# A change to a kernel

A Trainium2 kernel in raw Bass. Each change is traced through the code before it is run; then its result is given, and at the end why.

## The inputs

From the reference program:

~~~python
D_MODEL = 1024
BATCH = 1
SEQ = 256
DEPTH = 2
N_MEM = 256
N_MIXERS = 2
D_MIX = D_MODEL
ML_HEADS = 4
ML_HEAD_DIM = 192
ML_WIDTH = ML_HEADS * ML_HEAD_DIM
ML_CHUNK = 64
RG_WIDTH = 768
RG_BLOCKS = 8
RG_BLOCK_DIM = RG_WIDTH // RG_BLOCKS
RG_CONV = 4
RG_C = 8.0
XA_HEADS = 4
XA_HEAD_DIM = 64
XA_WIDTH = XA_HEADS * XA_HEAD_DIM
PEER_HEADS = 8
PEER_KEYS = 128
PEER_EXPERTS = PEER_KEYS * PEER_KEYS
PEER_HALF = 128
PEER_QDIM = 2 * PEER_HALF
PEER_TOPK = 16
PEER_TOK_BLOCK = 128
DN_ALPHA = (2 * DEPTH) ** 0.25
DN_BETA = (8 * DEPTH) ** -0.25
LN_EPS = 1e-5
N_A = (DEPTH + 1) // 2
N_B = DEPTH // 2
ML_IN = 4 * ML_WIDTH + 2 * ML_HEADS + XA_WIDTH
RG_IN = 2 * RG_WIDTH + XA_WIDTH
N_MIXERS_2 = 4
D_FF = 2816
EPS = 1e-6
S5_GROUP = 16
S5_GROUPS = D_MODEL // S5_GROUP
S5_STATE = 64
DT_MIN = 1e-3
DT_MAX = 1e-1
CONV_W = 31
GM_CHUNK = 128
GM_E = 2 * D_MODEL
GM_HEADS = 8
HEAD_DIM = 64
AT_HEADS = D_MODEL // HEAD_DIM
PATTERNS = ((128, 1), (512, 4), (2048, 16))
BLOCK = 128
def setup_inputs(seed=0):
    out = dict(first_inputs(seed))
    for name, value in second_inputs(seed + 1).items():
        if name != "x":
            out[name + "_2"] = value
    return out
def setup_inputs(seed=0):
    import zlib
    import numpy as np
    out = dict(_drawn_inputs(seed))
    spreads = {}
    factors = {'mlstm_norm_g': 8.0,
     'rglru_conv_b': 5.814,
     'rglru_b_a': 43.955,
     'rglru_b_x': 24.697,
     'peer_w_q': 5.595,
     'peer_subkeys': 5.583,
     'peer_u': 6.181,
     'peer_v': 5.592,
     's5_a_re_2': 200.0,
     's5_b_glu_2': 8.0,
     'cv_b_in_2': 8.0,
     'cv_dw_b_2': 5.117,
     'cv_ln_b_2': 8.0,
     'cv_b_out_2': 6.207,
     's5_a_im_2': 26.712,
     's5_log_dt_2': 28.576,
     's5_b_re_2': 37.168,
     's5_b_im_2': 36.848,
     's5_c_re_2': 37.264,
     's5_c_im_2': 37.32}
    for name, (base, spread) in spreads.items():
        noise = np.random.default_rng([zlib.crc32(name.encode()), seed]).standard_normal(out[name].shape)
        drawn = base * np.exp(spread * noise) if base else spread * noise
        out[name] = __import__('jax').numpy.asarray(drawn.astype(out[name].dtype))
    for name, factor in factors.items():
        out[name] = (out[name] * factor).astype(out[name].dtype)
    return out
~~~

## The kernel

This version passes the check below. Parts that the changes do not touch are left out, as marked.

~~~python
from contextlib import ExitStack
import numpy as np
import concourse.bass as bass
from concourse import mybir
ACT = mybir.ActivationFunctionType
ALU = mybir.AluOpType
AX = mybir.AxisListType.X
F32 = mybir.dt.float32
F32R = mybir.dt.float32r
U32 = mybir.dt.uint32
P = 128
S = 256
TT = S // P
D = 1024
KD = D // P
# ... lines 16 to 29 left out
PR_HEADS, PR_K = 8, 16
# ... lines 31 to 34 left out
CV_TAPS = 31
NEG = -3.0e38
ROUND = 12582912.0
# ... lines 38 to 46 stand in the diff
ARENA = 26000
class Steps:
    def __init__(self, who, found):
        self.who, self.found, self.n = who, found, 0
    def step(self, label=None):
        self.n += 1
        if label is not None:
            self.found[label] = (self.who, self.n)
        return 1
def weight_plan(A):
    plan = []
    def columns(name, w, c0, n, p=P):
        plan.append((name, w.rearrange("(k p) n -> p k n", p=p)[:, :, c0:c0 + n], p, w.shape[0] // p, n))
    def rows(name, w, r0, k, p=P):
        plan.append((name, w[r0:r0 + k * p, :].rearrange("(k p) n -> p k n", p=p), p, k, w.shape[1]))
    def mix_out(i, p_main, k_main):
        w = A["w_out"][i]
# ... lines 64 to 72 stand in the diff
    def ffn(l, s):
        for c in range(FF_T // 2):
            columns(f"w1.{l}{s}.{c}", A["ffn_w1_2"][l, s // 2], 256 * c, 256)
# ... lines 76 to 81 left out
    memory(0, 1)
    w = A["mlstm_w_in"][0]
    columns("m.gx", w, 4 * ML_W, 2 * ML_HEADS + XA_W)
# ... lines 85 to 91 stand in the diff
            plan.append((f"r.xq{c}.{t}", w[2 * P * c:2 * P * c + 2 * P, RG_W:2 * RG_W + XA_W].rearrange("(k p) n -> p k n", p=P), P, 2, RG_W + XA_W))
    def gates(t, a, b):
        for c in range(a, b):
            plan.append((f"r.g{c}.{t}", w[2 * P * c:2 * P * c + 2 * P, 0:RG_W].rearrange("(k p) n -> p k n", p=P), P, 2, RG_W))
    def outputs(t):
        for c in range(4):
            rows(f"wout1.{t}.{c}", A["w_out"][1], 256 * c, 2)
    def heads(*names):
        for name in names:
            columns(f"wq1.{name}", A["peer_w_q"][1], 256 * int(name[0]), 256)
    inputs(0, 0, 4)
# ... lines 103 to 116 stand in the diff
            for c in range(4):
                columns(f"s.in{c}", A["s5_w_in_2"][0], 256 * c, 256)
            for c in range(4):
# ... lines 120 to 122 left out
        else:
            for c in range(4):
                columns(f"c.a{c}", A["cv_w_in_2"][0], 256 * c, 256)
                columns(f"c.g{c}", A["cv_w_in_2"][0], D + 256 * c, 256)
            for c in range(4):
# ... lines 128 to 134 stand in the diff
    for name in names:
        if name in HOMES:
            continue
# ... lines 138 to 168 left out
def build(nc, A, out, known):
# ... lines 170 to 177 left out
    with ctx:
        base = {}
        def sb(name, shape, dt=F32):
            base[name] = -(-nc.sbuf_base // 32) * 32
            return ctx.enter_context(nc.sbuf_tensor(name, shape, dt))
        def over(name, which, at, *shape):
            return nc.alloc_sbuf_tensor_at(name, [P, *shape], F32R, offset=base[which] + 4 * at)
# ... lines 185 to 191 stand in the diff
        def by(label):
            who, n = known[label] if known is not None else ("pe_steps", 1)
            return sems[who], n
        def count_of(label):
            return by(label)[1]
        def landed(name, label):
            n = found.get(("count", name), 0) + 16
            found[("count", name)] = n
            found[label] = (name, n)
            return 16
        ring = sb("ring", [P, RING, SLOT])
        x_tok = sb("x_tok", [P, TT, D])
        x_fm = sb("x_fm", [P, KD, S])
# ... lines 205 to 219 left out
        acc = ctx.enter_context(nc.psum_tensor("acc", [P, 2 * TT, 512], F32))
        def area(at, *shape):
# ... lines 222 to 224 left out
            if len(shape) == 2:
                v = v.rearrange("p (a b) -> p a b", b=shape[1])
            elif len(shape) == 3:
                v = v.rearrange("p (a b c) -> p a b c", b=shape[1], c=shape[2])
            elif len(shape) == 4:
                v = v.rearrange("p (a b c d) -> p a b c d", b=shape[1], c=shape[2], d=shape[3])
# ... lines 231 to 234 left out
        TE = Steps("pe_steps", found)
        AC = Steps("act_steps", found)
        VE = Steps("dve_steps", found)
        PO = Steps("pool_steps", found)
        act, dve, pool, pe = nc.scalar, nc.vector, nc.gpsimd, nc.tensor
        engine_of = {"pe_steps": pe, "act_steps": act, "dve_steps": dve, "pool_steps": pool}
        tile_bank, last_in, banks, next_bank = {}, [None] * BANKS, list(range(BANKS)), [0]
        def open_tile(name):
            b = banks[next_bank[0]]
            if last_in[b] is not None:
                pe.wait_ge(*by("read " + last_in[b]))
            last_in[b], tile_bank[name], next_bank[0] = name, b, (next_bank[0] + 1) % len(banks)
            return ps[:, b, :]
        def use_banks(*which):
            banks[:] = which
            next_bank[0] = 0
        def tile_of(e, name):
            engine_of[e.who].wait_ge(pe_steps, count_of("tile " + name))
# ... lines 253 to 258 stand in the diff
            return ring[0:p, slot, 0:k * n].rearrange("p (k n) -> p k n", k=k)
        def mm(o, l, r, first, last):
            return pe.matmul(o, l, r, start=first, stop=last)
# ... lines 262 to 268 left out
        def act_split(name):
            slot, fill, _ = ring_at[name]
            last = hi_at[name][2]
            if last is not None:
                act.wait_ge(pe_steps, count_of("used " + last))
            act.wait_ge(sems[f"weights{slot}"], 16 * fill)
            act.copy(parts(name)[0], flat(name, ring, slot)).then_inc(act_steps, AC.step("hi " + name))
        def dve_split(name):
# ... lines 277 to 279 left out
            dve.wait_ge(sems[f"weights{slot}"], 16 * fill)
# ... lines 281 to 295 left out
        def row(name, e):
            i = rows_at[name]
            engine_of[e.who].wait_ge(sems[f"rows{i % ROWS}"], 16 * (i // ROWS + 1))
            return rowb[:, i % ROWS, :]
        def pe_transposes(name, src, n_tiles=KD):
            for c in range(n_tiles // 2):
                o = open_tile(f"{name}.{c}")
                for k in range(2):
                    for t in range(TT):
                        i = pe.transpose(o[:, 256 * k + 128 * t:256 * k + 128 * t + 128],
# ... lines 306 to 316 stand in the diff
            o = open_tile(name)
            for t in range(TT):
                for k in range(KD):
                    i = mm(o[:, n * t:n * t + n], lhs[:, k, 128 * t:128 * t + 128], w[:, k, 0:n], k == 0, k == KD - 1)
            i.then_inc(pe_steps, TE.step(f"tile {name}"))
        def release(name):
            found[f"used {name}"] = (TE.who, TE.n)
# ... lines 324 to 327 left out
        def pe_into_acc(name, names, lhs, between):
            n_all = sum(chunks[chunk_at[c]][3] for c in names)
            for t in range(TT):
                at = 0
                for c in names:
                    w = chunk(c, TE)
                    for k in range(w.shape[1]):
                        if t and at in between:
                            between[at]()
                        for half in range(2):
                            i = mm(acc_half(t, half), lhs(at)[:, tokens_of(t)], w[:, k, 512 * half:512 * half + 512], at == 0, at == n_all - 1)
# ... lines 339 to 342 left out
                    elif c == names[-1]:
# ... lines 344 to 349 left out
        def pe_attention_scores(i, q, heads):
            pe.wait_ge(act_steps, count_of(f"xq{i} ready"))
# ... lines 352 to 432 left out
        def dve_ln_centred(t, g):
            dve.scalar_tensor_tensor(x_tok[:, t, :], x_tok[:, t, :], ln_ag[:, t, 0:1], row(g, VE), ALU.subtract, ALU.mult).then_inc(
                dve_steps, VE.step(f"row {g}"))
        def dve_ln_scaled(t, b, label):
            dve.scalar_tensor_tensor(x_tok[:, t, :], x_tok[:, t, :], ln_std[:, t:t + 1], row(b, VE), ALU.mult, ALU.add).then_inc(
# ... lines 438 to 456 left out
        def dve_peer_ln(i, t, part):
# ... lines 458 to 466 left out
            elif part == 1:
# ... lines 468 to 471 left out
                dve.tensor_scalar(ln_std[:, t:t + 1], ln_ag[:, t, 1:2], LN_EPS, None, ALU.add).then_inc(dve_steps, VE.step(f"var peer{i}.{t}"))
            elif part == 2:
                dve_ln_centred(t, g)
            else:
                dve.wait_ge(act_steps, count_of(f"std peer{i}.{t}"))
# ... lines 477 to 489 left out
        def x_transposed(name, e, out_of, scale=None, func=None):
            for c in range(KD // 2):
# ... lines 492 to 495 left out
                if scale is None:
                    dst = out_of[:, 2 * c:2 * c + 2, :].rearrange("p a b -> p (a b)")
                    ins = act.copy(dst, o) if e is AC else dve.tensor_copy(dst, o)
                    ins.then_inc(sems[e.who], e.step(f"read {name}.{c}"))
                else:
                    for k in range(2):
                        dst, sc = out_of[:, 2 * c + k, :], scale[:, 2 * c + k:2 * c + k + 1]
                        if e is AC:
# ... lines 504 to 506 left out
                        ins.then_inc(sems[e.who], e.step(f"read {name}.{c}"))
        def wait_transposed(e, name):
            for c in range(KD // 2):
                engine_of[e.who].wait_ge(*by(f"read {name}.{c}"))
# ... lines 511 to 515 left out
        def sp_inputs():
            nc.sync.dma_start(mem_tok, A["mem"][0].rearrange("(t p) d -> p t d", p=P)).then_inc(memory, landed("memory", "mem loaded"))
        def home_of(name):
            where = sc[:, :, PR_HEADS * PR_KEYS:] if name == "wq0.4" else rowb[:, 0:ROWS:ROWS - 1, :]
            return where.rearrange("p a (k n) -> p a k n", k=4)
        def sp_weights():
            for i, (name, src, p, k, n) in enumerate(chunks):
                if i == 2:
                    nc.sync.dma_start(x_tok[:, :, :], A["x"][0].rearrange("(t p) d -> p t d", p=P)).then_inc(tokens, landed("tokens", "x loaded"))
                    nc.sync.wait_ge(memory, count_of("mem loaded"))
                if name == "wq0.4":
                    nc.sync.wait_ge(pe_steps, count_of("tile xo0.1"))
# ... lines 528 to 537 stand in the diff
                    nc.sync.wait_ge(pe_steps, count_of(f"v used {HELD[name]}"))
                if last is not None:
                    nc.sync.wait_ge(pe_steps, count_of("used " + last))
                if name == "r.ai":
                    nc.sync.wait_ge(dve_steps, count_of("gate blocks cleared"))
                    for gate, w in enumerate((A["rglru_w_a"][0], A["rglru_w_x"][0])):
                        blocks = ring[:, slot, 896 * gate:896 * gate + 896].rearrange("p (a c) -> p a c", a=2)
                        for pair, pieces in ((blocks, GATE_PIECES), (gate_corners[:, 2 * gate:2 * gate + 2, :], GATE_CORNERS)):
                            for b, r0, r1, c0, c1, row_at, col_at in pieces:
                                nc.sync.dma_start(pair[row_at:row_at + r1 - r0, :, col_at:col_at + c1 - c0],
                                                  w[b::4, r0:r1, c0:c1].rearrange("g i j -> i g j")).then_inc(
                                    sems["gate_blocks"], landed("gate_blocks", "gate blocks loaded"))
                    continue
                nc.sync.dma_start(ring[0:p, slot, 0:k * n].rearrange("p (k n) -> p k n", k=k), src).then_inc(sems[f"weights{slot}"], landed(f"weights{slot}", f"chunk {name}"))
# ... lines 552 to 581 left out
        def act_param_loads(loads):
            for dst, src in loads:
                act.dma_start(dst, src).then_inc(params, landed("params", "params loaded"))
# ... lines 585 to 750 left out
        def wait_transposed_n(e, name, n):
            for c in range(n // 2):
                engine_of[e.who].wait_ge(act_steps, count_of(f"read {name}.{c}"))
        def act_mlstm():
            o = tile_of(AC, "m.xq")
            act.copy(xq0.rearrange("p a b -> p (a b)"), o).then_inc(act_steps, AC.step("read m.xq"))
# ... lines 757 to 800 left out
        def dve_mlstm():
# ... lines 802 to 887 left out
            for t in range(TT):
                dve.tensor_tensor(h_tok[:, t, :], h_tok[:, t, :], g, ALU.mult).then_inc(dve_steps, VE.step("row mnorm"))
# ... lines 890 to 905 left out
        def small(at, slots, *shape):
            n = int(np.prod(shape))
            return [area(at + n * s, *shape) for s in range(slots)]
# ... lines 909 to 913 left out
        ex, dots, gel, coef = small(22968, 2, PR_K), small(23000, 2, PR_K), small(23032, 2, PR_K), small(23064, 2, PR_K)
        nmx, sm = small(23096, 2, 1), small(23098, 2, 1)
        NJ = TT * PR_HEADS
# ... lines 917 to 927 stand in the diff
            return J // NJ, J % NJ // PR_HEADS, J % PR_HEADS
        def token_row_banks(i, t):
# ... lines 930 to 934 left out
        def scores(i, o, h, ts):
            for t in ts:
                for half in range(2):
                    ins = mm(o[:, 256 * (t - ts[0]) + 128 * half:256 * (t - ts[0]) + 128 * half + 128],
                             qT[:, h % 2, half, tokens_of(t)], skT[:, 2 * i + half, :], True, True)
            return ins
        def pe_head_of_tile(i, h, t):
            w = chunk(f"wq{i}.{h}", TE)
            wait_features(f"xp{i}", t)
            o = open_tile(f"pq{i}.{h}.{t}")
            for half in range(2):
                for k in range(KD):
                    ins = mm(o[:, P * half:P * half + P], w[:, k, P * half:P * half + P], x_fm[:, k, tokens_of(t)], k == 0, k == KD - 1)
# ... lines 948 to 950 left out
            scores(i, o, h, (t,)).then_inc(pe_steps, TE.step(f"tile ps{i}.{h}.{t}"))
        def pe_query(i, h, t, w):
# ... lines 953 to 959 stand in the diff
            o = open_tile(f"ps{i}.{h}.{t}")
            scores(i, o, h, (t,)).then_inc(pe_steps, TE.step(f"tile ps{i}.{h}.{t}"))
# ... lines 962 to 978 stand in the diff
                o = open_tile(f"ps0.{h}")
                scores(0, o, h, range(TT)).then_inc(pe_steps, TE.step(f"tile ps0.{h}"))
# ... lines 981 to 988 left out
                    use_banks(2, 3)
            if J == 1 and k == 12:
# ... lines 991 to 1007 stand in the diff
            elif (j, k) == (10, 9):
                pe_tile_attention(t)
            elif j == 11 and k in (0, 2, 4, 6):
                pe_mix_piece(t, k // 2)
            elif (j, k) == (11, 11):
                pe_tokens("xp1", t)
        def pe_second_heads(J, k):
            for name, at, k_query, k_scores in HEADS:
# ... lines 1016 to 1018 left out
                if k == k_query:
                    w = chunk(f"wq1.{head_chunk(name)}", TE)
                    if name == "0.0":
                        wait_features("xp1", 0)
                    if name == "6":
                        wait_features("xp1", 1)
                    if t:
# ... lines 1026 to 1032 stand in the diff
                elif k == k_scores:
                    pe.wait_ge(act_steps, count_of(f"read pq1.{h}"))
                    o = open_tile(f"ps1.{h}")
                    scores(1, o, h, range(TT)).then_inc(pe_steps, TE.step(f"tile ps1.{h}"))
        def pe_peers():
# ... lines 1038 to 1042 left out
            release("wq0.0")
            for J in range(STEPS):
                i, t, h = place_of(J)
                if J and h == 0:
                    pe.wait_ge(dve_steps, count_of(f"u used {PR_K * J - 1}"))
                for k in range(PR_K):
# ... lines 1049 to 1061 left out
                    pe.wait_ge(sems[f"v_rows{g % V_SLOTS}"], 16 * (g // V_SLOTS + 1))
# ... lines 1063 to 1065 left out
                    ins.then_inc(pe_steps, TE.step(f"v used {g}"))
# ... lines 1067 to 1078 left out
        def act_recurrent(t, j):
            if j == 8:
                if t == 0:
# ... lines 1082 to 1090 stand in the diff
                act_decays(t)
                act_tile_turned(t)
                act_factor(t)
                act_tile_attention(t)
            elif j == 11:
# ... lines 1096 to 1098 left out
        def act_peers():
# ... lines 1100 to 1103 left out
            def read_head_of_tile(i, h, t):
                o = tile_of(AC, f"pq{i}.{h}.{t}")
                act.copy(qT[:, h % 2, :, tokens_of(t)], o[:, 0:256].rearrange("p (a n) -> p a n", a=2)).then_inc(act_steps, AC.step(f"read pq{i}.{h}.{t}"))
# ... lines 1107 to 1129 left out
            for J in range(STEPS):
                b = J % 2
                for k in range(PR_K):
# ... lines 1133 to 1143 left out
                    if J:
                        act.wait_ge(pe_steps, count_of(f"v used {PR_K * (J - 1) + k}"))
# ... lines 1146 to 1177 left out
        def dve_select(J):
# ... lines 1179 to 1208 left out
            if J >= 4:
                dve.wait_ge(pe_steps, count_of(f"v used {PR_K * (J - 4) + PR_K - 1}"))
# ... lines 1211 to 1214 left out
        def act_x_row(i, t):
# ... lines 1216 to 1223 left out
            for half in range(2):
                act.copy(x_row(i, t)[:, 512 * half:512 * half + 512], x_tok[:, t, 512 * half:512 * half + 512]).then_inc(act_steps, AC.step(f"x row {i}.{t}"))
        def dve_dots(J, k0, k1):
# ... lines 1227 to 1230 left out
            if k0 == 0 and h == 0:
                dve.wait_ge(act_steps, count_of(f"x row {i}.{t}"))
            for k in range(k0, k1):
                g = PR_K * J + k
                dve.wait_ge(sems[f"u_rows{g % U_SLOTS}"], 16 * (g // U_SLOTS + 1))
                r = u_ring[:, g % U_SLOTS, :]
                dve.tensor_tensor_reduce(r, r, x_row(i, t), 1.0, 0.0, ALU.mult, ALU.add, dots[b][:, k:k + 1]).then_inc(dve_steps, VE.step(f"u used {g}"))
            found[f"dots {J}{coef_part(J, k1 - 1)[1]}"] = (VE.who, VE.n)
        def dve_coef(J, k=0):
# ... lines 1240 to 1251 left out
        def dve_value_rows():
            J = STEPS - 1
            dve.wait_ge(act_steps, count_of("x scaled"))
            for k in range(DVE_FROM, PR_K):
                g = PR_K * J + k
                dve.wait_ge(sems[f"v_rows{g % V_SLOTS}"], 16 * (g // V_SLOTS + 1))
                dve.scalar_tensor_tensor(x_tok[:, 1, :], v_ring[:, g % V_SLOTS, :], coef[J % 2][:, k:k + 1], x_tok[:, 1, :],
                                         ALU.mult, ALU.add).then_inc(dve_steps, VE.step(f"v used {g}"))
                dve.wait_ge(dve_steps, VE.n)
        def dve_recurrent(t, j, at):
            if j == 9 and at in (4, 8):
                dve_peer_ln(0, t, at // 2 - 2)
                dve_peer_ln(0, t, at // 2 - 1)
            elif j == 10 and at in (4, 6, 8):
                if t == 0 and at == 4:
# ... lines 1267 to 1276 stand in the diff
            elif (j, at) == (11, 12):
                dve_recurrent_input(t)
                dve_recurrent_scan(t)
                dve_recurrent_out(t)
            elif (j, at) == (12, 8):
                dve_mix_ln(1, t)
        def dve_peers():
# ... lines 1284 to 1286 left out
            def between(J, at):
# ... lines 1288 to 1293 left out
                second = J - NJ - PR_HEADS
# ... lines 1295 to 1332 left out
        def pool_peers():
            def gather(J, k, ring_, sem_, slots, used, table):
                g = PR_K * J + k
                if g >= slots:
                    pool.wait_ge(*by(f"{used} used {g - slots}"))
                pool.indirect_dma_start(ring_[:, g % slots, :], None, table,
                                                  bass.IndirectOffsetOnAxis(ix[J % 4][:, k:k + 1].bitcast(U32), 0),
                                                  element_offset=0).then_inc(sems[f"{sem_}{g % slots}"], landed(f"{sem_}{g % slots}", f"{sem_} {g}"))
# ... lines 1341 to 1354 left out
            for J in range(STEPS + 1):
                if J == 2:
                    pool_rows(5, 7)
# ... lines 1358 to 1364 stand in the diff
                for k in range(PR_K):
                    if J < STEPS:
                        gather(J, k, u_ring, "u_rows", U_SLOTS, "u", u_table)
# ... lines 1368 to 1375 left out
        def i_g_of(t):
            return x_fm[:, 0:RG_K, tokens_of(t)]
# ... lines 1378 to 1381 left out
        def factor_of(t):
            return mix_fm[:, 0:RG_K, tokens_of(1 - t)]
        def xq_of(t):
            return mix_fm[:, RG_K:KD, tokens_of(1 - t)]
# ... lines 1386 to 1390 left out
        def pe_input_piece(t, c):
            w = chunk(f"r.xq{c}.0" if c < 3 else f"r.xq{c}.{t}", TE)
            if c == 0:
                wait_features("xrt", t)
                pe.wait_ge(dve_steps, count_of(f"acc peer0.{t} read"))
            for k in range(2):
                for n in range(KD):
                    i = mm(acc_half(t, n // 4)[:, P * (n % 4):P * (n % 4) + P], w[:, k, P * n:P * n + P], x_fm[:, 2 * c + k, tokens_of(t)],
                           c == 0 and k == 0 and n % 4 == 0, c == 3 and k == 1 and n % 4 == 3)
            i.then_inc(pe_steps, TE.step())
            found[f"tile r.xq.{t}"] = (TE.who, TE.n)
            if t or c == 3:
                found["used " + (f"r.xq{c}.0" if c < 3 else f"r.xq{c}.{t}")] = (TE.who, TE.n)
        def pe_gate_piece(t, c):
# ... lines 1405 to 1412 left out
            i.then_inc(pe_steps, TE.step(f"used r.g{c}.{t}"))
            found[f"tile r.g.{t}"] = (TE.who, TE.n)
        def pe_gate_pair(t, pair):
            if t == 0 and pair == 0:
                pe.wait_ge(sems["gate_blocks"], count_of("gate blocks loaded"))
            xc = xc_of(t)
            blocks = ring[:, ring_at["r.ai"][0], 0:4 * 448].rearrange("p (g c) -> p g c", g=4)
            tile = open_tile(f"r.ri{pair}.{t}")
            low, high = slice(0, 64), slice(64, P)
            for m in (pair, pair + 3):
                half, k = m // 3, m % 3
                for b in range(3 * half, 3 * half + (2, 3, 3)[k]):
                    pe.wait_ge(dve_steps, count_of(f"xc {b}.{t}"))
                for gate in range(2):
                    at = 256 * half + P * gate
                    g, out_ = 2 * gate + half, tile[:, at:at + P]
                    own, x_own = blocks[:, g, P * k:P * k + P], xc[:, m, :]
                    if k == 1:
                        mm(out_[low, :], blocks[high, g, 384:448], xc[high, m - 1, :], True, False)
                        mm(out_[high, :], blocks[low, g, 384:448], xc[low, m + 1, :], True, False)
                        i = mm(out_, own, x_own, False, True)
                    else:
                        part, x_next = (low, xc[low, m + 1, :]) if k == 0 else (high, xc[high, m - 1, :])
                        mm(out_, own, x_own, True, False)
                        i = mm(out_, gate_corners[part, g, :], x_next, False, True)
            i.then_inc(pe_steps, TE.step(f"tile r.ri{pair}.{t}"))
        def pe_tile_scores(t, side):
            pe.wait_ge(act_steps, count_of(f"read r.q.{t}"))
            pe.wait_ge(act_steps, count_of("kv1 ready"))
            o = open_tile(f"xs1.{t}.{side}")
            rows = slice(64 * side, 64 * side + 64)
            for pair in range(2):
                i = mm(o[:, 256 * pair:256 * pair + 256], xq_of(t)[rows, pair, :], k_mem[rows, 1, pair, :], True, True)
            i.then_inc(pe_steps, TE.step(f"tile xs1.{t}.{side}"))
# ... lines 1447 to 1464 left out
        def pe_mix_piece(t, c):
# ... lines 1466 to 1474 left out
            i.then_inc(pe_steps, TE.step(f"used wout1.{t}.{c}"))
# ... lines 1476 to 1482 left out
        def act_gates(t):
            act.wait_ge(pe_steps, count_of(f"tile r.g.{t}"))
            act.activation(mix_fm[:, 0:4, tokens_of(t)], acc_half(t, 0).rearrange("p (a b) -> p a b", a=4), ACT.Gelu).then_inc(act_steps, AC.step())
            act.activation(mix_fm[:, 4:6, tokens_of(t)], acc_half(t, 1)[:, 0:2 * P].rearrange("p (a b) -> p a b", a=2), ACT.Gelu).then_inc(
# ... lines 1487 to 1519 left out
        def act_tile_attention(t):
            o = tile_of(AC, f"xo1.{t}")
            act.copy(mix_fm[:, RG_K:KD, tokens_of(t)], o[:, 0:2 * P].rearrange("p (a b) -> p a b", a=2)).then_inc(act_steps, AC.step(f"read xo1.{t}"))
        def dve_gate_blocks():
            dve.wait_ge(pe_steps, count_of("used " + ring_at["r.ai"][2]))
# ... lines 1525 to 1537 left out
        def dve_recurrent_inputs(t):
# ... lines 1539 to 1543 left out
            dve.wait_ge(pe_steps, count_of(f"tile r.xq.{t}"))
# ... lines 1545 to 1562 left out
        def dve_tile_maxima(t):
            for side in range(2):
                o = tile_of(VE, f"xs1.{t}.{side}").rearrange("p (h m) -> p h m", h=2)
                mx = x_max[:, 2 * side:2 * side + 2]
                dve.tensor_reduce(mx, o, AX, ALU.max).then_inc(dve_steps, VE.step())
                dve.wait_ge(dve_steps, VE.n)
                dve.tensor_scalar(mx, mx, -XA_DH ** -0.5, None, ALU.mult).then_inc(dve_steps, VE.step(f"xmax1.{t}.{side}"))
# ... lines 1570 to 1615 left out
        def tokens_of(t):
            return slice(P * t, P * t + P)
# ... lines 1618 to 1621 left out
        def act_post(n, src, t, gain, ready, junk):
            if t == 0:
                act.sqrt(spare, spare).then_inc(act_steps, AC.step())
            act.wait_ge(*by(ready(t)))
            act.wait_ge(act_steps, AC.n)
            for half in range(2):
                if half:
                    act.wait_ge(dve_steps, count_of(f"gain {n}.{t}.1"))
                act.activation(junk[:, 512 * half:512 * half + 512], src(t, half), ACT.Square, accum_out=psq_of[:, t, half:half + 1]).then_inc(act_steps, AC.step(f"psq {n}.{t}.{half}"))
# ... lines 1631 to 1633 left out
        def dve_post(n, src, t, tmp, ready, last):
            g = row("post" + n[3:], VE)
            dve.wait_ge(*by(ready(t)))
            for half in (1, 0):
                if half == 0:
                    dve.wait_ge(act_steps, count_of(f"psq {n}.{t}.0"))
                dve.tensor_tensor(tmp[:, t, 512 * half:512 * half + 512], src(t, half), g[:, 512 * half:512 * half + 512], ALU.mult).then_inc(
# ... lines 1641 to 1663 left out
        def pe_tokens(n, t, warm=0):
# ... lines 1665 to 1668 left out
            if n[:3] == "mid":
                pe.wait_ge(dve_steps, count_of(f"hn {n}.{t}"))
                src = lambda k: hn[:, t, 128 * k:128 * k + 128]
            else:
                pe.wait_ge(dve_steps, count_of(f"x {n}.{t}"))
                src = lambda k: x_tile(t, k)
# ... lines 1675 to 1679 left out
        def act_halves(n, t):
            for half in range(2):
                o = tile_of(AC, f"{n}t.{t}.{half}")
                for q in range(4):
                    m = 4 * half + q
                    act.activation(x_hi[:, m, tokens_of(t)], o[:, P * q:P * q + P], ACT.Copy, scale=pre_scale(n)[:, m:m + 1]).then_inc(
                        act_steps, AC.step(f"x hi {n}.{t}.{half}"))
        def dve_halves(n, t):
            for half in range(2):
                o = tile_of(VE, f"{n}t.{t}.{half}")
                dve.wait_ge(act_steps, count_of(f"x hi {n}.{t}.{half}"))
                for q in range(4):
                    m = 4 * half + q
                    dve.scalar_tensor_tensor(x_lo[:, m, tokens_of(t)], o[:, P * q:P * q + P], pre_scale(n)[:, m:m + 1],
                                             x_hi[:, m, tokens_of(t)].bitcast(F32), ALU.mult, ALU.subtract).then_inc(
# ... lines 1695 to 1698 left out
        def act_feature_half(n, t):
            o = tile_of(AC, f"{n}t.{t}.0")
            for q in range(4):
                act.activation(x_fm[:, q, tokens_of(t)], o[:, P * q:P * q + P], ACT.Copy, scale=pre_scale(n)[:, q:q + 1]).then_inc(
                    act_steps, AC.step(f"read {n}t.{t}.0"))
        def act_plain(n, t):
            for half in range(2):
                o = tile_of(AC, f"{n}t.{t}.{half}")
                act.copy(x_fm[:, 4 * half:4 * half + 4, tokens_of(t)], o.rearrange("p (k n) -> p k n", k=4)).then_inc(
                    act_steps, AC.step(f"read {n}t.{t}.{half}"))
        def dve_feature_half(n, t):
            o = tile_of(VE, f"{n}t.{t}.1")
            for q in range(4):
                dve.tensor_scalar(x_fm[:, 4 + q, tokens_of(t)], o[:, P * q:P * q + P], pre_scale(n)[:, 4 + q:5 + q], None, ALU.mult).then_inc(
                    dve_steps, VE.step(f"read {n}t.{t}.1"))
        def wait_features(n, t):
            for half in range(2):
                pe.wait_ge(*by(f"read {n}t.{t}.{half}"))
# ... lines 1717 to 1735 left out
        def dve_boundary(n, nxt, src, tmp, ready, first=None):
# ... lines 1737 to 1760 left out
        def pe_ffn(l, s, before, nxt, tail):
# ... lines 1762 to 1798 left out
            for c in range(whole):
                down(c, range(TT)).then_inc(pe_steps, TE.step(f"used w2.{l}{s}.{c}"))
# ... lines 1801 to 1806 left out
            for c in range(whole, FF_T // 2):
# ... lines 1808 to 1810 left out
                if c < FF_T // 2 - 1:
                    ins.then_inc(pe_steps, TE.step(f"used w2.{l}{s}.{c}"))
# ... lines 1813 to 1816 left out
        def act_ffn(l, s, nxt, after=()):
            n = f"ffn{l}{s}"
            names = ffn_chunks(l, s)
            def hidden(i):
                c, t = UNITS[i]
                o = tile_of(AC, f"{n}h.{i}")
                act.copy(a_hi[:, 2 * c:2 * c + 2, tokens_of(t)], o[:, 0:256].rearrange("p (f n) -> p f n", f=2)).then_inc(
# ... lines 1824 to 1842 left out
        def dve_ffn(l, s, nxt, after=()):
            n = f"ffn{l}{s}"
            names = ffn_chunks(l, s)
            def hidden(i):
# ... lines 1847 to 1849 left out
                dve.tensor_tensor(a_lo[:, 2 * c:2 * c + 2, tokens_of(t)], o[:, 0:256].rearrange("p (f n) -> p f n", f=2),
                                  a_hi[:, 2 * c:2 * c + 2, tokens_of(t)].bitcast(F32), ALU.subtract).then_inc(dve_steps, VE.step(f"gated {n}.{i}"))
# ... lines 1852 to 1871 left out
        def pe_out(n, names, lhs, nxt, ready, ready_second=None, lhs_split=None):
            n_all = sum(chunks[chunk_at[c]][3] for c in names)
            for t in range(TT):
# ... lines 1875 to 1877 left out
                for name in names:
# ... lines 1879 to 1892 left out
                    if t and name != names[-1]:
                        ins.then_inc(pe_steps, TE.step(f"used {name}"))
# ... lines 1895 to 1945 left out
        def pool_s5_loads():
            for n, name in enumerate(("s5_c_re_2", "s5_c_im_2")):
                for two in range(2):
                    pool.dma_start(c_raw[:, n, :, 64 * two:64 * two + 64],
                                            A[name][0].rearrange("(m g) h p -> (g h) m p", g=8)).then_inc(s5_c, landed("s5_c", "s5 c loaded"))
            for n, name in enumerate(("s5_b_re_2", "s5_b_im_2")):
                for two in range(2):
                    pool.dma_start(b_raw[64 * two:64 * two + 64, n, :, :],
                                            A[name][0].rearrange("(j two) p h -> two p j h", two=2)[two]).then_inc(s5_b, landed("s5_b", "s5 b loaded"))
        def pe_s5():
# ... lines 1956 to 1959 left out
            for c in range(1, 4):
# ... lines 1961 to 1963 left out
                if c < 3:
                    part = c - 1
                    pe.wait_ge(s5_c, count_of("s5 c loaded"))
# ... lines 1967 to 1985 left out
            def drive(g):
# ... lines 1987 to 1990 left out
                if g % 2 == 0:
                    pe.wait_ge(*by(f"read s.u{g // 2}"))
# ... lines 1993 to 2036 left out
        def u4_rows(e, c):
            o = tile_of(e, f"s.u{c}")
            for m in range(S5_L):
                for q in range(4):
                    dst = u4[32 * m:32 * m + 32, 8 * c + q:8 * c + 8:4, :]
                    src = o[32 * q:32 * q + 32, :].rearrange("p (a c m) -> p m a c", a=2, m=S5_L)[:, m, :, :]
                    ins = act.copy(dst, src) if e is AC else dve.tensor_copy(dst, src)
                    ins.then_inc(sems[e.who], e.step(f"read s.u{c}"))
        def y_rows(l, q, half):
            dst = y_fm[32 * q:32 * q + 32, 4 * half:4 * half + 4, l::S5_L]
            src = y_lo[half][32 * l:32 * l + 32, q::4, :]
# ... lines 2048 to 2090 left out
        def act_s5():
# ... lines 2092 to 2126 left out
            def rows_y(half):
                act.wait_ge(act_steps, AC.n)
                act.wait_ge(pe_steps, count_of("s.y 5"))
                for q in range(S5_L - Y_ACT[half], S5_L):
                    for l in range(S5_L):
                        dst, src = y_rows(l, q, half)
                        act.copy(dst, src).then_inc(act_steps, AC.step(f"y act {half}"))
# ... lines 2134 to 2223 left out
        def c_power(eng, E, k, t1, t2):
            states = near_states if E is VE else of_states
            eng.tensor_tensor(t1, cpu[:, 0, :, :, :], states(V_AR[k]), ALU.mult).then_inc(sems[E.who], E.step())
            eng.tensor_tensor(t2, cpu[:, 0, :, :, :], states(V_AI[k]), ALU.mult).then_inc(sems[E.who], E.step())
            eng.wait_ge(sems[E.who], E.n)
            eng.tensor_tensor(cpu[:, k, 0, :, :], t1[:, 0, :, :], t2[:, 1, :, :], ALU.add).then_inc(sems[E.who], E.step())
# ... lines 2230 to 2311 left out
        def dve_s5():
# ... lines 2313 to 2348 left out
            for q in range(S5_L - Y_ACT[0]):
                for l in range(S5_L):
                    dst, src = y_rows(l, q, 0)
                    dve.tensor_copy(dst, src).then_inc(dve_steps, VE.step("y dve 0"))
            dve.wait_ge(act_steps, count_of("y gelu 3"))
            for q in range(S5_L - Y_ACT[1]):
                for l in range(S5_L):
                    dst, src = y_rows(l, q, 1)
# ... lines 2357 to 2580 left out
        def pool_rows(a, b):
            plan = row_plan(A)
            for i in range(a, b):
                name, src = plan[i]
# ... lines 2585 to 2689 left out
~~~

## The check

Each version is built for the chip and then run in the instruction-level simulator with its race detector on. The run must end, and the outputs must be finite and agree with the reference within bounds. A version can fail by a data race, a semaphore race, a deadlock, NaN or inf, wrong values, a read of memory that it has not written, or a refusal by the build. The simulator fills memory that was never written with NaN and refuses most reads of bytes that still belong to an earlier tile.

## Change 1, to the kernel above

~~~diff
--- before.py
+++ after.py
@@ -38,9 +38,9 @@
 RING, SLOT = 6, 2112
 SHARED_SLOTS = {"r.xq0.0": 0, "r.xq1.0": 1, "r.xq2.0": 2, "r.xq3.0": 3, "r.ai": 4,
                 "r.g0.0": 5, "r.g1.0": 3, "r.g2.0": 5, "r.g3.0": 3, "wout1.0.0": 5, "wout1.0.1": 3, "wout1.0.2": 5, "wout1.0.3": 3,
-                "wq1.0.0": 5, "wq1.1.0": 3, "wq1.2.0": 5, "wq1.3": 3, "r.xq3.1": 5, "r.g0.1": 0, "r.g1.1": 1, "wq1.4": 2, "r.g2.1": 5, "r.g3.1": 0,
-                "wq1.5": 1, "wout1.1.0": 5, "wout1.1.1": 0, "wout1.1.2": 5, "wout1.1.3": 0, "wq1.6": 5, "wq1.7": 0,
-                "wq1.0.1": 3, "wq1.1.1": 2, "wq1.2.1": 1}
+                "wq1.0.0": 5, "wq1.1.0": 3, "wq1.2": 5, "wq1.3": 3, "r.xq3.1": 0, "r.g0.1": 1, "r.g1.1": 2, "r.g2.1": 0, "r.g3.1": 1,
+                "wq1.5": 2, "wout1.1.0": 0, "wout1.1.1": 1, "wout1.1.2": 0, "wout1.1.3": 1, "wq1.6": 0, "wq1.7": 1,
+                "wq1.0.1": 0, "wq1.1.1": 3}
 BANKS = 4
 HI_SLOTS = 6
 U_SLOTS = V_SLOTS = 8
@@ -64,9 +64,9 @@
         for c in range(k_main // 2):
             rows(f"wout{i}.{c}", w, 2 * c * p_main, 2, p_main)
         rows(f"wout{i}.x", w, k_main * p_main, 2)
-    def peer(i, between=None):
-        for c in range(8):
-            if c == between:
+    def peer(i):
+        for c in (0, 1, 4, 5, 2, 3, 6, 7):
+            if c == 2:
                 memory(1, 0)
                 memory(1, 1)
             columns(f"wq{i}.{c}", A["peer_w_q"][i], 256 * c, 256)
@@ -85,7 +85,7 @@
     for c in range(12):
         columns(f"m.{c}", w, 256 * c, 256)
     mix_out(0, P, ML_K)
-    peer(0, between=2)
+    peer(0)
     w = A["rglru_w_in"][0]
     def inputs(t, a, b):
         for c in range(a, b):
@@ -103,14 +103,14 @@
     plan.append(("r.ai", None, P, 4, 448))
     gates(0, 0, 4)
     outputs(0)
-    heads("0.0", "1.0", "2.0", "3")
+    heads("0.0", "1.0", "2", "3")
     inputs(1, 3, 4)
     gates(1, 0, 2)
     heads("4")
     gates(1, 2, 4)
     heads("5")
     outputs(1)
-    heads("6", "7", "0.1", "1.1", "2.1")
+    heads("6", "7", "0.1", "1.1")
     for l in range(DEPTH):
         ffn(l, 0)
         if l == 0:
@@ -128,7 +128,7 @@
                 rows(f"c.out{c}", A["cv_w_out_2"][0], 256 * c, 2)
         ffn(l, 2)
     return plan
-HOMES = ("wq0.4", "wq0.5")
+HOMES = ("wq0.4", "wq0.5", "wq1.4")
 def slots_of(names, slots, start, fixed=()):
     at, last, fills = start, {}, {}
     place = {}
@@ -185,7 +185,7 @@
         names = (["pe_steps", "act_steps", "dve_steps", "pool_steps", "params", "tokens", "memory", "stored"]
                  + [f"weights{i}" for i in range(RING)] + [f"rows{i}" for i in range(ROWS)]
                  + [f"u_rows{i}" for i in range(U_SLOTS)] + [f"v_rows{i}" for i in range(V_SLOTS)]
-                 + ["s5_b", "s5_c", "gate_blocks", "home_4", "home_5"])
+                 + ["s5_b", "s5_c", "gate_blocks", "scores_home", "rows_home"])
         sems = {n: ctx.enter_context(nc.semaphore(n)) for n in names}
         pe_steps, act_steps, dve_steps, pool_steps, params, tokens, memory, stored, s5_b, s5_c = (
             sems[n] for n in ("pe_steps", "act_steps", "dve_steps", "pool_steps", "params", "tokens", "memory", "stored", "s5_b", "s5_c"))
@@ -253,6 +253,10 @@
             return ps[:, tile_bank[name], :]
         def chunk(name, e=None):
             _, _, p, k, n = chunks[chunk_at[name]]
+            if name in HOMES:
+                if e is not None:
+                    engine_of[e.who].wait_ge(*by(f"chunk {name}"))
+                return home_of(name)
             slot, fill, _ = ring_at[name]
             if e is not None:
                 engine_of[e.who].wait_ge(sems[f"weights{slot}"], 16 * fill)
@@ -306,11 +310,13 @@
                                          src(t, 2 * c + k), ident[:, :])
                 i.then_inc(pe_steps, TE.step(f"tile {name}.{c}"))
             TE.found[f"{name} transposed"] = (TE.who, TE.n)
+        def columns_of(w, k, at, n):
+            return w[:, k // 4, k % 4, at:at + n] if len(w.shape) == 4 else w[:, k, at:at + n]
         def pe_columns(name, w, rhs, m=P, k_tiles=KD):
             o = open_tile(name)
             for half in range(2):
                 for k in range(k_tiles):
-                    i = mm(o[0:m, 256 * half:256 * half + 256], w[:, k, half * m:half * m + m], rhs[:, k, :],
+                    i = mm(o[0:m, 256 * half:256 * half + 256], columns_of(w, k, half * m, m), rhs[:, k, :],
                            k == 0, k == k_tiles - 1)
             i.then_inc(pe_steps, TE.step(f"tile {name}"))
         def pe_token_rows(name, w, lhs, n=256):
@@ -528,10 +534,12 @@
                     nc.sync.wait_ge(dve_steps, count_of(f"y mlstm {ML_K // 2 - 1}"))
                 if name == "wq0.5":
                     nc.sync.wait_ge(dve_steps, count_of("row mnorm"))
+                if name == "wq1.4":
+                    nc.sync.wait_ge(dve_steps, count_of("row ln2b0"))
                 if name in HOMES:
+                    home = "scores_home" if name == "wq0.4" else "rows_home"
                     for part in range(2):
-                        nc.sync.dma_start(home_of(name)[:, part], src[:, 4 * part:4 * part + 4, :]).then_inc(
-                            sems["home_" + name[4:]], landed("home_" + name[4:], f"chunk {name}"))
+                        nc.sync.dma_start(home_of(name)[:, part], src[:, 4 * part:4 * part + 4, :]).then_inc(sems[home], landed(home, f"chunk {name}"))
                     continue
                 slot, _, last = ring_at[name]
                 if name in HELD:
@@ -917,11 +925,11 @@
         STEPS = DEPTH * NJ
         DVE_FROM = 12
         HEADS = (("0.0", 14, 0, 3), ("1.0", 14, 8, 11), ("2.0", 15, 12, 15), ("3.0", 16, 2, 5), ("4.0", 17, 14, 15), ("5.0", 18, 12, 15),
-                 ("6", 19, 12, 15), ("3.1", 20, 2, 5), ("4.1", 20, 6, 9), ("7", 20, 12, 15), ("5.1", 21, 2, 5), ("0.1", 21, 8, 11),
-                 ("1.1", 22, 2, 5), ("2.1", 22, 10, 13))
+                 ("6", 19, 12, 15), ("3.1", 20, 2, 5), ("4.1", 20, 6, 9), ("7", 20, 12, 15), ("5.1", 21, 2, 5), ("2.1", 21, 8, 11),
+                 ("0.1", 21, 13, 15), ("1.1", 22, 2, 5))
         PASS = (2, PR_HEADS)
         def head_chunk(name):
-            return name if name[0] in "012" else name[0]
+            return name if name[0] in "01" else name[0]
         def on_dve(J, k):
             return J == STEPS - 1 and k >= DVE_FROM
         def place_of(J):
@@ -953,7 +961,7 @@
             o = open_tile(f"pq{i}.{h}.{t}")
             for half in range(2):
                 for k in range(KD):
-                    ins = mm(o[:, P * half:P * half + P], w[:, k, P * half:P * half + P], x_fm[:, k, tokens_of(t)], k == 0, k == KD - 1)
+                    ins = mm(o[:, P * half:P * half + P], columns_of(w, k, P * half, P), x_fm[:, k, tokens_of(t)], k == 0, k == KD - 1)
             ins.then_inc(pe_steps, TE.step(f"tile pq{i}.{h}.{t}"))
         def pe_query_scores(i, h, t):
             pe.wait_ge(act_steps, count_of(f"read pq{i}.{h}.{t}"))
@@ -962,17 +970,7 @@
         def pe_first_heads(J, k):
             def query(h):
                 name = f"wq0.{h}"
-                if name in HOMES:
-                    pe.wait_ge(sems[f"home_{h}"], count_of(f"chunk {name}"))
-                    w = home_of(name)
-                    o = open_tile(f"pq0.{h}")
-                    for half in range(2):
-                        for k in range(KD):
-                            i = mm(o[:, 256 * half:256 * half + 256], w[:, k // 4, k % 4, P * half:P * half + P], x_fm[:, k, :],
-                                   k == 0, k == KD - 1)
-                    i.then_inc(pe_steps, TE.step(f"tile pq0.{h}"))
-                else:
-                    pe_columns(f"pq0.{h}", chunk(name, TE), x_fm)
+                pe_columns(f"pq0.{h}", chunk(name, TE), x_fm)
                 release(name)
             def query_scores(h):
                 pe.wait_ge(act_steps, count_of(f"read pq0.{h}"))
@@ -991,17 +989,17 @@
                 pe_head_of_tile(0, 1, 1)
                 release("wq0.1")
         def pe_recurrent(t, j, k):
-            if (j, k) == (8, 7):
+            if (j, k) == (8, 8):
                 pe_tokens("xrt", t)
-            elif j == 8 and k in (9, 11, 13, 15):
-                pe_input_piece(t, (k - 9) // 2)
-            elif j == 9 and k in (1, 2):
-                pe_tile_scores(t, k - 1)
-            elif j == 9 and k in (4, 6, 8, 10):
+            elif j == 8 and k in (10, 12, 14, 15):
+                pe_input_piece(t, (10, 12, 14, 15).index(k))
+            elif j == 9 and k in (5, 7, 9, 11):
                 pe_gate_piece(t, k // 2 - 2)
-            elif j == 9 and k in (11, 12, 13):
-                pe_gate_pair(t, k - 11)
-                if t and k == 13:
+            elif j == 9 and k in (6, 8):
+                pe_tile_scores(t, k // 2 - 3)
+            elif j == 9 and k in (12, 13, 14):
+                pe_gate_pair(t, k - 12)
+                if t and k == 14:
                     release("r.ai")
             elif (j, k) == (10, 4):
                 pe_tile_turned(t)
@@ -1026,7 +1024,7 @@
                         pe_query(1, h, int(t), w)
                     else:
                         pe_columns(f"pq1.{h}", w, x_fm)
-                    if name not in ("3.0", "4.0", "5.0"):
+                    if name not in ("2.0", "3.0", "4.0", "5.0"):
                         release(f"wq1.{head_chunk(name)}")
                 elif k == k_scores and t:
                     pe_query_scores(1, h, int(t))
@@ -1082,9 +1080,9 @@
                     act_lam()
                 act_sqrt(f"peer0.{t}", ln_std[:, t:t + 1])
                 act_plain("xrt", t)
-                act.wait_ge(pe_steps, count_of(f"tile r.xq.{t}"))
+            elif j == 9:
+                act.wait_ge(dve_steps, count_of(f"read r.x.{t}"))
                 act.copy(xq_of(t), acc_half(t, 1)[:, 2 * P:4 * P].rearrange("p (a b) -> p a b", a=2)).then_inc(act_steps, AC.step(f"read r.q.{t}"))
-            elif j == 9:
                 act_tile_exps(t)
                 act_gates(t)
             elif j == 10:
@@ -1267,10 +1265,10 @@
                     dve_softplus()
                 if at == 4:
                     dve_recurrent_inputs(t)
-                if at == 6:
-                    dve_tile_maxima(t)
                 dve_recurrent_conv(t, at // 2 - 2)
-            elif (j, at) == (11, 4):
+            elif (j, at) == (10, 12):
+                dve_tile_maxima(t)
+            elif (j, at) == (11, 6):
                 dve_tile_shares(t)
             elif (j, at) == (11, 8):
                 dve_input_factor(t)
@@ -1358,7 +1356,8 @@
                 if J == 5:
                     pool.wait_ge(pe_steps, count_of("used wq0.5"))
                     pool_rows(3, 5)
-                if J == NJ + 3:
+                if J == NJ + 7:
+                    pool.wait_ge(pe_steps, count_of("used wq1.4"))
                     pool_rows(7, 9)
                 if J < STEPS:
                     pool.wait_ge(dve_steps, count_of(f"ix {J}"))
~~~

### Trace

1. The diff, in order.
 - SHARED_SLOTS: ring slots 0, 1, 2, 3 and 5 are dealt anew from `wq1.2` on. `wq1.4` leaves the ring, and `wq1.2.0`/`wq1.2.1` become one chunk `wq1.2`.
 - `peer`: order 0,1,4,5, memory(1,*), 2,3,6,7. `heads` calls follow the new names.
 - HOMES gains `wq1.4`. Semaphores are renamed `scores_home` and `rows_home`.
 - `chunk` handles homes, and `columns_of` indexes 3-D or 4-D weights.
 - `sp_weights`: `wq1.4` waits for "row ln2b0".
 - HEADS: 2.1 moves to J=21 (8, 11), 0.1 to (21; 13, 15), 1.1 stays.
 - `pe_query`, `pe_first_heads`: shared indexing.
 - `pe_recurrent`: new k positions; gate pieces now start before the scores.
 - `act_recurrent`: the r.q read moves to j=9 behind "read r.x".
 - DVE: maxima at (10,12), shares at (11,6).
 - Pool: rows 7 and 8 at J=NJ+7=23 after "used wq1.4".

2. Peer order. Homes take no ring slot, so the ring order 0, 1, memory, 2, 3, 6, 7 is unchanged. Does SP now block memory(1,0) too early on "tile xo0.1" or "row mnorm"? The chunks before it in the ring are wout0.0, .1, .2, wout0.x, wq0.0 and wq0.1. Under cyclic placement over six slots (the placement lines are left out) memory(1,0) waits for wout0.0 anyway. That use lies after the mLSTM norm row, so the earlier home waits add no cycle.

3. Ring slots, second half, by (J,k) on PE.
 - Slot 5: wq1.0.0 is released at (14,0), then wq1.2, queried at (15,12), held to (21,8). `name not in ("2.0", ...)` skips the first release and 2.1 makes it.
 - Slot 3: wq1.1.0 at (14,8), wq1.3 released at (20,2), wq1.1.1 needed at (22,2).
 - Slot 0: r.xq0.0 is used by tile 1 at (16,10). r.xq3.1 is needed at (16,15). r.g2.1 is needed at (17,9), wout1.1.0 at (19,0), wout1.1.2 at (19,4), wq1.6 at (19,12), wq1.0.1 at (21,13).
 - Slot 1: r.xq1.0 at (16,12), r.g0.1 at (17,5), r.g3.1 at (17,11), wout1.1.1 at (19,2), wout1.1.3 at (19,6), wq1.7 at (20,12).
 - Slot 2: r.xq2.0 at (16,14), r.g1.1 at (17,7), wq1.5 at (18,12), released (21,2).
 Every predecessor is released before its successor is needed, and the SP order is the plan order. For tile 0, r.g1.0 in slot 3 follows r.xq3.0, used at j=8, k=15, and is needed at j=9, k=7. No cycle.

4. wq1.4 home. The bytes are `rowb[:, 0:ROWS:ROWS - 1, :]`, two rows of 1024 = 4*256 each, so `w[:, k // 4, k % 4, ...]` covers k=0..7. Who else uses them? With rows 3,4 and 7,8 assigned to the same two places, SP waits for the last "row ln2b0", DVE's tile 1 LN at j=9, at=8, hence J=17. The centred step with the gain precedes the scaled step on DVE, and its count covers both. Pool's row 7 and 8 DMAs wait for "used wq1.4", released with 4.1 at (20,6), since "4.0" is excluded and "4.1" is not. PE waited for the home's landing before that, so the DMA writes are ordered too. ROWS and the row plan are left out, but wq0.5 with rows 3 and 4 implies the same pairing.

5. Does SP waiting for DVE at (17,8) starve PE? `pe_tokens("xrt", 1)` at PE (16,8) needs the x of that very LN, so DVE (17,8) precedes PE (16,8). r.g2.1, behind wq1.4 on SP, is needed only at (17,9). It closes.

6. `rows_home`: wq0.5 lands at 32, wq1.4 at 64 (two DMAs of 16 each). Could the wait for 32 be met by wq1.4's increments? wq1.4 is issued after DVE J=17, long after PE consumed wq0.5 ("used wq0.5" gates rows 3 and 4, which that LN reads). The Trainium skill's DMA page says only the full count proves landing; the full 64 is waited for. No semaphore race.

7. HEADS. Select for head h of tile 1 is step 24+h. 0.1 now has scores at (21,15), a lead of three steps. 4.0 (17,15) for step 20 and 7 (20,15) for step 23 have the same lead. 2.1 is earlier than before. qT slot h%2=0: 2.1's scores issue at k=11 and 0.1's query at k=13. ACT's copy waits for tile pq1.0.1, later on PE than ps1.2.1, and the skill's TensorE page says matmuls complete in program order. Closed.

8. Recurrent order on DVE and PE. Maxima at DVE (10,12) need scores at PE (9,8). To reach (10,12), DVE needs u rows up to (10,11). Pool's v gathers before that reach about (9,10), needing v used (9,2). No cycle. PE (9,12) opens r.ri0 with a bank last holding xs1.t.0, read by ACT after the maxima; DVE conv (10,8) comes before. Shares at (11,6) feed PE (10,4): u (11,5) needs v (10,4), which needs v used (9,12). Closed.

9. ACT. The old j=8 block could wait for r.xq at PE (8,15), so it stands after the factors of the same J. The j=9 block likewise stands after the factors of its own J. Waiting for "read r.x.t" (DVE at (10,4)) stalls only until DVE has read. If DVE's hidden part waited for "read r.q" there would be a cycle, but the printed lines show DVE waiting directly for `tile r.xq.{t}`. "read r.x" implies r.xq complete, so the removed PE wait is covered, and DVE and ACT no longer read that bank together. xq_of(t) is written later than before and read by the scores at (9,6), which wait for "read r.q".

10. Gate pieces before scores. Formerly `pe_tile_scores` waited for "read r.q" ahead of the gate pieces. Now piece 0 issues at (9,5) and writes acc_half(t,1)[:, 0:2P], the bank from which ACT copies columns 2P:4P. The skill's PSUM page makes a PE write against an ACT read in one bank a collision. Is there a wait inside `pe_gate_piece`? Its body is left out (eight lines), so the deciding wait is not visible. Modelled on `pe_input_piece`, weight fetch, c==0 test, two loops and a two-line matmul make six lines, leaving room for two waits, which fits "read r.x" and "read r.q". Open but not shown broken.

11. Weighing. Slots, home bytes, counts and lookahead all close. The riskiest access is the first gate write into acc_half(t,1) against ACT's moved r.q copy. If its wait is missing, a PSUM race results; if DVE waits for ACT in a hidden line, a deadlock. No printed line shows either. The new home is closed by `dve_steps, count_of("row ln2b0")` and Pool's wait for "used wq1.4". The forecast is a pass.

Verdict before the run: it passes the check (chance of passing: 71 in 100).

### Result

The version passed the check. It also gave the right result on a Trainium2 chip.

## Why change 1 passed

A near version failed with a data race:

~~~text
PsumBankConflict: PSUM bank conflict (core 0): DVE READ(acc) and the earlier Activation READ(acc) both use PSUM bank 5, partitions 0-31, and nothing orders them: the earlier instruction is Activation instruction #320 and engine DVE is only synchronized with Activation instructions through #303.
Prior Instruction I-9546 : ACT TensorCopy wait:S[pe_steps]>=265 out=[dt.float32@mix_fm_set+1664:[[2560, 128], [256, 2], [1, 128]]] in=[dt.float32@acc_set+768:[[2048, 128], [1, 256]]]  update:S[act_steps]++1
Current Instruction I-13652 : DVE TensorCopy out=[dt.float32@arena_set+23627:[[26000, 128], [131, 2], [1, 128]]] in=[dt.float32@acc_set+512:[[2048, 128], [1, 256]]]  update:S[dve_steps]++1
~~~

From that version to this one:

~~~diff
--- before.py
+++ after.py
@@ -1082,5 +1082,5 @@
                 act_plain("xrt", t)
             elif j == 9:
-                act.wait_ge(pe_steps, count_of(f"tile r.xq.{t}"))
+                act.wait_ge(dve_steps, count_of(f"read r.x.{t}"))
                 act.copy(xq_of(t), acc_half(t, 1)[:, 2 * P:4 * P].rearrange("p (a b) -> p a b", a=2)).then_inc(act_steps, AC.step(f"read r.q.{t}"))
                 act_tile_exps(t)
~~~

The weakest place is PSUM bank 5. For tile 0, `acc_half(t, 1)` holds query rows in columns 256 to 511, which ACT copies, and recurrent input in the first 256, which DVE copies.

The rule comes from the Trainium skill's PSUM page: two engines must not access one bank and quadrant at once, two reads and disjoint columns included.

This change moves ACT's copy from j == 8 to j == 9. The near version waited there only for `tile r.xq.{t}`, PE's completion. Its message names the result: ACT read `acc_set+768`, DVE read `acc_set+512`, both in bank 5. DVE was synchronized with ACT only through #303, while the copy is #320.

The version here waits for `count_of(f"read r.x.{t}")` on `dve_steps`, so ACT's copy starts after DVE's reads. PE's result is covered as well, because `dve_recurrent_inputs` waits for `tile r.xq.{t}` first. No cycle formed, so DVE does not wait for that ACT copy in its left-out lines before those reads.

In the kernel before the change, ACT copied at j == 8 and DVE read at its (10, 4). DVE's later waits on ACT likely covered that earlier copy; those lines are left out.

The trace in hindsight. Step 9 decided it: it read the new wait as ordering ACT behind DVE and covering the removed PE wait. Its words "no longer read that bank together" are false about the earlier kernel, which passed the race check with the copy at j == 8; only the near version had the two reads unordered.

Step 11 ranked the first gate write against ACT's copy as riskiest, while the near run failed on the ACT and DVE reads.

Step 10 estimated hidden lines of `pe_gate_piece`. The pass shows that an order exists there, not which wait gives it. Step 9's doubt about a DVE wait on "read r.q" is settled too: no deadlock. Steps 2 and 4 leaned on unprinted placement, `ROWS` and row plan, step 9 on the unprinted place of the factors.

To carry over. When an engine's read of a PSUM bank is moved later, check its order against every other engine's access to that bank, reads of other columns included; a wait on the PE that filled the bank does not order two readers.
